# A change to a kernel

A Trainium2 kernel in Tile. Each change is traced through the code before it is run; then its result is given, and at the end why.

## The inputs

From the reference program:

~~~python
D_MODEL = 1024
BATCH = 1
SEQ = 512
DEPTH = 2
HEAD_DIM = 64
EPS = 1e-6
N_BRANCH = 3
CONV_WIDTH = D_MODEL
CONV_KERNEL = 31
RET_HEADS = 4
RET_QK_DIM = D_MODEL // RET_HEADS
RET_V_DIM = 2 * RET_QK_DIM
RET_CHUNK = 128
RET_THETA = 10000.0
ATTN_HEADS = D_MODEL // HEAD_DIM
ATTN_KV_HEADS = 4
ATTN_WINDOW = 128
ATTN_BLOCK = 128
ROPE_THETA = 500000.0
ROPE_DIM = HEAD_DIM // 4
IN_SPLITS = (
    2 * CONV_WIDTH,
    CONV_WIDTH,
    RET_HEADS * RET_QK_DIM,
    RET_HEADS * RET_QK_DIM,
    RET_HEADS * RET_V_DIM,
    RET_HEADS * RET_V_DIM,
    ATTN_HEADS * HEAD_DIM,
    ATTN_KV_HEADS * HEAD_DIM,
    ATTN_KV_HEADS * HEAD_DIM,
    ATTN_HEADS * HEAD_DIM,
    N_BRANCH * D_MODEL,
)
IN_WIDTH = sum(IN_SPLITS)
DEPTH_2 = 1
CHUNK = 64
GM_BLOCK = 128
GM_GROUP_DIM = 128
GM_WIDTH = D_MODEL
GM_GROUPS = GM_WIDTH // GM_GROUP_DIM
HG_DK = 128
HG_DV = 128
HG_HEADS = D_MODEL // 128
HG_KWIDTH = HG_HEADS * HG_DK
HG_WIDTH = HG_HEADS * HG_DV
HG_CHUNK = 16
def setup_inputs(seed=0):
    out = dict(first_inputs(seed))
    for name, value in second_inputs(seed + 1).items():
        if name != "x":
            out[name + "_2"] = value
    return out
def setup_inputs(seed=0):
    import zlib
    import numpy as np
    out = dict(_drawn_inputs(seed))
    spreads = {}
    factors = {'conv_b': 3.066,
     'conv_ln_g': 5.144,
     'conv_ln_b': 5.909,
     'q_norm_g': 8.0,
     'k_norm_g': 8.0,
     'attn_sink': 8.0}
    for name, (base, spread) in spreads.items():
        noise = np.random.default_rng([zlib.crc32(name.encode()), seed]).standard_normal(out[name].shape)
        drawn = base * np.exp(spread * noise) if base else spread * noise
        out[name] = __import__('jax').numpy.asarray(drawn.astype(out[name].dtype))
    for name, factor in factors.items():
        out[name] = (out[name] * factor).astype(out[name].dtype)
    return out
~~~

## The kernel

This version passes the check below. Parts that the changes do not touch are left out, as marked.

~~~python
import math
from contextlib import ExitStack
import numpy as np
import concourse.bass as bass
import concourse.tile as tile
from concourse import mybir
from concourse._compat import with_exitstack
F32 = mybir.dt.float32
F32R = mybir.dt.float32r
I32 = mybir.dt.int32
AF = mybir.ActivationFunctionType
ALU = mybir.AluOpType
AX = mybir.AxisListType
PSUM = bass.MemoryType.PSUM
D = 1024
S = 512
KT = D // 128
NT = S // 128
DFF = 2816
FT = DFF // 128
NSLOT = 69
WB = 3
NBLOCKS = 3808 + 8 * FT + 32
NCHUNK = NBLOCKS // 8
O_GLU, O_CG, O_RQ, O_RK, O_RV, O_RG = 0, 2048, 3072, 4096, 5120, 7168
O_AQ, O_AK, O_AV, O_AG, O_GL = 9216, 10240, 10496, 10752, 11776
U2, V2, Q2, F2, I2, G2, GA2, GB2 = (1024 * i for i in range(8))
CK = {}
_c = 0
for _n, _w in (("ident", 128), ("cos", 512), ("sin", 512), ("diff", 896), ("amask", 384),
               ("acos", 64), ("asin", 64), ("m1", 128), ("m2", 128)):
    CK[_n] = (_c, _w)
    _c += _w
CK_W = _c
VK = {}
# ... lines 36 to 45 left out
VK_W = _c
ALPHA = 2.0 ** 0.25
ALL, HALVES = slice(0, 512), (slice(0, 256), slice(256, 512))
FULL_1, FULL_2 = 2, 3
MC = 6
C_OUT, C_V, C_O = 2 * 156 - 8, 2 * 156, 2 * 156 + 4 + 64 + 16
HOLD = set(range(C_OUT + FULL_1, C_OUT + 8)) | set(range(C_O + FULL_2, C_O + 8))
class Kern:
    def __init__(self, ctx, tc, ap):
        self.tc, self.nc, self.ap = tc, tc.nc, ap
        nc = self.nc
        self.V, self.A, self.T = nc.vector, nc.scalar, nc.tensor
        pool = lambda n, b, **k: ctx.enter_context(tc.tile_pool(name=n, bufs=b, **k))
        self.cp = pool("cp", 1)
        self.sp = pool("sp", NSLOT)
        self.rp = pool("rp", WB)
# ... lines 62 to 77 left out
    def nm(self, p):
        self.n += 1
        return f"{p}{self.n}"
    def slot(self, dt=F32):
        return self.sp.tile([128, 512], dt, tag="s", name=self.nm("s"))
    def small(self, shape, dt=F32, tag="m", bufs=3):
        return self.smp.tile(shape, dt, tag=f"{tag}{shape[1]}", name=self.nm("m"), bufs=bufs)
    def mm(self):
        return self.mmp.tile([128, 512], F32, tag="mm", name=self.nm("pm"))
    def acc(self):
        return self.acp.tile([128, 512], F32, tag="ac", name=self.nm("pa"))
    def misc(self):
        return self.mip.tile([128, 512], F32, tag="mi", name=self.nm("pi"))
    def ck(self, n):
        o, w = CK[n]
        return self.ckt[:, o:o + w]
    def vk(self, n, l=None):
        o, w = VK[(n, l) if l is not None else n]
        return self.vkt[:, o:o + w]
    def _load_raw(self):
        if self.nraw < NCHUNK:
            g = self.nraw
            t = self.rp.tile([128, 1024], F32, tag="raw", name=f"raw{g}")
            self.nc.sync.dma_start(t, self.ap["w"][g])
            self.raw[g] = t
            self.nraw += 1
    def _split_next(self):
# ... lines 105 to 107 left out
        while self.nraw <= c:
            self._load_raw()
        raw = self.raw.pop(c)
        if c in HOLD:
            parts = [self.split(raw[:, i * 512:i * 512 + 512]) for i in range(2)]
            self.hi[c], self.lo[c] = [x[0] for x in parts], [x[1] for x in parts]
        else:
            h = self.hp.tile([128, 1024], F32R, tag="hi", name=f"hi{c}")
            l = self.lp.tile([128, 1024], F32R, tag="lo", name=f"lo{c}")
            self.A.copy(h, raw)
            self.V.tensor_tensor(out=l, in0=raw, in1=h.bitcast(F32), op=ALU.subtract)
            self.hi[c], self.lo[c] = h, l
        self.nsplit += 1
# ... lines 121 to 134 left out
    def mm3(self, out, lh, ll, rh, rl, start, stop):
        T = self.T
        T.matmul(out, lhsT=lh, rhs=rh, start=start, stop=False)
        T.matmul(out, lhsT=lh, rhs=rl, start=False, stop=False)
        T.matmul(out, lhsT=ll, rhs=rh, start=False, stop=stop)
    def fm(self, key, cols, rhs, blocks=None, ts=None):
        ps = self.mm()
        if ts is not None:
            ps = ps[:, 0:ts.stop - ts.start]
        for k, (rh, rl) in enumerate(rhs):
            wh, wl = self.take(key, 128 * k, cols) if blocks is None else blocks[k]
            if ts is not None:
                rh, rl = rh[:, ts], rl[:, ts]
            self.mm3(ps, wh, wl, rh, rl, k == 0, k == len(rhs) - 1)
        return ps
    def tm(self, key, cols, h, halves=False):
        ps = [self.acc() for _ in range(NT)]
        for tiles in ((0, 1), (2, 3)) if halves else (range(NT),):
            for k in range(KT):
                wh, wl = self.take(key, 128 * k, cols, 512)
                hh, hl = h[k]
                for t in tiles:
                    ts = slice(t * 128, t * 128 + 128)
                    self.mm3(ps[t], hh[:, ts], hl[:, ts], wh, wl, k == 0, k == KT - 1)
                if k % 2 == 1 and (k < KT - 1 or 0 in tiles and halves):
                    yield None
        yield ps
    def split(self, src):
        h, l = self.slot(F32R), self.slot(F32R)
        self.A.copy(h, src)
        self.V.tensor_tensor(out=l, in0=src, in1=h.bitcast(F32), op=ALU.subtract)
        return h, l
    def tt(self, out, a, b, op):
        return self.V.tensor_tensor(out=out, in0=a, in1=b, op=op)
    def stt(self, out, a, s, b, op0, op1):
        self.V.scalar_tensor_tensor(out=out, in0=a, scalar=s, in1=b, op0=op0, op1=op1)
    def ts(self, out, a, s1, s2, op0, op1=None):
        if op1 is None:
            self.V.tensor_scalar(out=out, in0=a, scalar1=s1, scalar2=None, op0=op0)
        else:
            self.V.tensor_scalar(out=out, in0=a, scalar1=s1, scalar2=s2, op0=op0, op1=op1)
    def act(self, out, a, f, scale=1.0, bias=0.0, accum=None):
        kw = {} if accum is None else {"accum_out": accum}
        self.A.activation(out, a, f, bias=bias, scale=scale, **kw)
    def rsqrt(self, v, n):
        i = self.small([128, n], I32, tag="i")
        y = self.small([128, n])
        a = self.small([128, n])
        self.ts(i, v.bitcast(I32), 1, None, ALU.logical_shift_right)
        self.ts(y.bitcast(I32), i, -1.0, float(0x5F3759DF), ALU.mult, ALU.add)
        for _ in range(3):
            self.tt(a, y, y, ALU.mult)
            self.stt(a, a, -0.5, v, ALU.mult, ALU.mult)
            self.stt(y, a, 1.5, y, ALU.add, ALU.mult)
        return y
    def token_sums(self, t, ts=slice(0, S)):
        ps = self.misc()
        n = (ts.stop - ts.start) // 128
        for i in range(n):
            o = ts.start + i * 128
            self.T.matmul(ps[:, i:i + 1], lhsT=t[:, o:o + 128], rhs=self.ones[:, 0:1],
                          start=True, stop=True, skip_group_check=True)
        return ps[:, 0:n]
    def spread(self, r):
        n = r.shape[1]
        dg = self.slot()[:, 0:128 * n]
        self.tt(dg.rearrange("p (t m) -> p t m", t=n), self.ck("ident").unsqueeze(1).to_broadcast([128, n, 128]),
                r.unsqueeze(2).to_broadcast([128, n, 128]), ALU.mult)
        ps = self.misc()[:, 0:128 * n]
        self.T.matmul(ps, lhsT=self.ones, rhs=dg, start=True, stop=True)
        return ps
    def var_eps(self, src, n, scale, eps):
        v = self.small([128, n])
        self.ts(v, src, scale, eps, ALU.mult, ALU.add)
        return v
    def sq_add(self, acc, x, ts=slice(0, S)):
        sq = self.slot()
        self.act(sq[:, ts], x[:, ts], AF.Square)
        if acc is None:
            return sq
        self.tt(acc[:, ts], acc[:, ts], sq[:, ts], ALU.add)
        return acc
    def sum_add(self, acc, xs, m, ts=slice(0, S)):
        if m == 1:
            acc = self.slot()
            self.tt(acc[:, ts], xs[0][:, ts], xs[1][:, ts], ALU.add)
        elif m > 1:
            self.tt(acc[:, ts], acc[:, ts], xs[m][:, ts], ALU.add)
        return acc
    def scaled(self, x, g):
        h, l = self.slot(F32R), self.slot(F32R)
        self.act(h, x, AF.Copy, scale=g)
        self.stt(l, x, g, h.bitcast(F32), ALU.mult, ALU.subtract)
        return h, l
    def rms_r(self, acc):
        r = self.rsqrt(self.var_eps(self.token_sums(acc), NT, 1.0 / D, 1e-6), NT)
        self.r = r
        r2 = self.small([128, NT], tag="r2")
        self.tt(r2, r, r, ALU.mult)
        self.r2 = r2
        self.rb = self.spread(r)
    def rms_h(self, xs, g, ks):
        rb, h, late = self.rb, self.h, []
        for k in ks:
            t = self.slot()
            self.stt(t, xs[k], g[:, k:k + 1], rb, ALU.mult, ALU.mult)
            hh, hl = self.slot(F32R), self.slot(F32R)
            self.A.copy(hh, t)
            late.append((hl, t, hh))
            h.append((hh, hl))
            if len(late) > 1:
                self.low(*late[-2])
        self.low(*late[-1])
    def low(self, l, x, h):
        self.tt(l, x, h.bitcast(F32), ALU.subtract)
    def step_ln(self, st, xs, m, ts, eps):
        n = (ts.stop - ts.start) // 128
        if m < MC:
            st["acc"] = self.sum_add(st.get("acc"), xs, m, ts)
            if m < MC - 1:
                return None
            c = self.small([128, n])
            self.ts(c, self.token_sums(st.pop("acc"), ts), 1.0 / (128 * MC), None, ALU.mult)
            cb = self.spread(c)
            q = None
            for k in range(KT):
                self.tt(xs[k][:, ts], xs[k][:, ts], cb, ALU.subtract)
                if k < MC:
                    q = self.sq_add(q, xs[k], ts)
            st["q"] = [q]
            return None
        st["q"].append(self.sq_add(None, xs[m], ts))
        if m < KT - 1:
            return None
        ps = self.misc()
        for i in range(n):
            tok = slice(ts.start + i * 128, ts.start + i * 128 + 128)
            for o, parts in ((0, xs[MC:]), (n, st["q"])):
                for x in parts:
                    self.T.matmul(ps[:, o + i:o + i + 1], lhsT=x[:, tok], rhs=self.ones[:, 0:1], start=x is parts[0],
                                  stop=x is parts[-1], skip_group_check=True)
        d, v, d2 = self.small([128, n]), self.small([128, n]), self.small([128, n])
        self.ts(d, ps[:, 0:n], 1.0 / D, None, ALU.mult)
        self.ts(v, ps[:, n:2 * n], 1.0 / D, eps, ALU.mult, ALU.add)
        self.tt(d2, d, d, ALU.mult)
        self.tt(v, v, d2, ALU.subtract)
        r = self.rsqrt(v, n)
        db = self.spread(d)
        for k in range(KT):
            self.tt(xs[k][:, ts], xs[k][:, ts], db, ALU.subtract)
        return self.spread(r)
    def ln_h(self, xs, rb, g, b, ts, h):
        late = []
        for k in range(KT):
            t = xs[k][:, ts]
            self.stt(t, t, g[:, k:k + 1], rb, ALU.mult, ALU.mult)
            if len(h) == k:
                h.append((self.slot(F32R), self.slot(F32R)))
            hh, hl = h[k][0][:, ts], h[k][1][:, ts]
            self.act(hh, t, AF.Identity, bias=b[:, k:k + 1])
            late.append((hl, t, b[:, k:k + 1], hh.bitcast(F32), ALU.add, ALU.subtract))
            if k > 0:
                self.stt(*late[k - 1])
        self.stt(*late[-1])
    def unit(self):
        for _ in range(self.bg_rate):
            if self.bg is None:
                return
            try:
                next(self.bg)
            except StopIteration:
                self.bg = None
    def drain(self):
        while self.bg is not None:
            try:
                next(self.bg)
            except StopIteration:
                self.bg = None
    def go(self, *gens):
        for g in gens:
            for _ in g:
                self.unit()
    def weave(self, dense, core, nd=1):
        dl, cl = True, True
        while dl or cl:
            for _ in range(nd):
                if dl:
                    try:
                        next(dense)
                        self.unit()
                    except StopIteration:
                        dl = False
            if cl:
                try:
                    next(core)
                except StopIteration:
                    cl = False
    def conv_ab(self, l, ms):
        for m in ms:
            pb = self.fm(("w_in", l), O_GLU + D + m * 128, self.h)
            t = self.slot()
            self.act(t, pb, AF.Tanh, scale=0.5)
            yield
            pa = self.fm(("w_in", l), O_GLU + m * 128, self.h)
            v = self.slot()
            self.stt(v, t, 1.0, pa, ALU.add, ALU.mult)
            self.cv.append(v)
            yield
    def conv_taps(self, l):
        dw = self.small([128, 248], tag="dw", bufs=1)
        self.ts(dw, self.vk("dw", l), 0.5, None, ALU.mult)
        cb = self.vk("conv_b", l)
        ys, acc = [], None
        for m in range(KT):
            v = self.cv[m]
            self.cv[m] = None
            y = self.slot()
            self.ts(y, v, dw[:, m * 31 + 15:m * 31 + 16], cb[:, m:m + 1], ALU.mult, ALU.add)
            yield
            for k in range(31):
# ... lines 355 to 366 left out
        for _ in range(3):
            yield
        ps = self.token_sums(acc)
        m_ = self.small([128, NT])
        self.ts(m_, ps, 1.0 / D, None, ALU.mult)
        for _ in range(3):
            yield
        mb = self.spread(m_)
        sq = None
        for k in range(KT):
            self.tt(ys[k], ys[k], mb, ALU.subtract)
            sq = self.sq_add(sq, ys[k])
            yield
        for _ in range(3):
            yield
        r = self.rsqrt(self.var_eps(self.token_sums(sq), NT, 1.0 / D, 1e-6), NT)
        for _ in range(3):
            yield
        rb = self.spread(r)
        g, b = self.vk("ln_g", l), self.vk("ln_b", l)
        for k in range(KT):
            y = ys[k]
            self.tt(y, y, rb, ALU.mult)
            self.ts(y, y, g[:, k:k + 1], b[:, k:k + 1], ALU.mult, ALU.add)
            t = self.slot()
# ... lines 392 to 395 left out
    def conv_gate(self, l):
        self.yc = []
        for k in range(KT):
            ps = self.fm(("w_in", l), O_CG + k * 128, self.h)
            t, y = self.slot(), self.slot()
            self.act(t, ps, AF.Tanh, scale=0.5)
            self.stt(t, t, 1.0, ps, ALU.add, ALU.mult)
            self.stt(y, self.cy[k], 0.25, t, ALU.mult, ALU.mult)
            self.cy[k] = None
            self.yc.append(self.split(y))
            yield
    def branch_out(self, l, i, key, ys):
        bg = self.hbg
        for m in range(KT):
# ... lines 410 to 415 left out
            for k in range(n):
                wh, wl = self.take(key, 128 * k, m * 128)
                rh, rl = ys[k]
                self.mm3(ps, wh, wl, rh, rl, k == 0, k == n - 1)
                if k % 8 == 7 and k < n - 1:
                    yield
            if self.first_branch:
# ... lines 423 to 428 left out
            yield
        self.first_branch = False
    def ret_table(self, l, hd):
        df = self.ck("diff")
        e = self.ep.tile([128, 896], F32, tag="e", name=self.nm("e"))
        u = self.ep.tile([128, 896], F32, tag="e", name=self.nm("e"))
        self.ts(e, df, 0.0, self.lg[:, hd:hd + 1], ALU.max, ALU.mult)
        self.ts(u, df, 0.0, self.nlg[:, 4 + hd:5 + hd], ALU.min, ALU.mult)
        self.tt(e, e, u, ALU.add)
        self.act(e, e, AF.Exp)
        return e
    def ret_rot(self, l, off):
        cos, sin = self.ck("cos"), self.ck("sin")
        p1 = self.fm(("w_in", l), off, self.h)
        a, b = self.slot(), self.slot()
# ... lines 444 to 449 left out
        self.tt(d, p2, cos, ALU.mult)
        self.tt(a, a, c, ALU.subtract)
        last = self.tt(b, b, d, ALU.add)
        self.rotated = [self.split(a), self.split(b)]
        self.last = last
        yield
    def ret_qk(self, l, hd):
        yield from self.ret_rot(l, O_RQ + hd * 256)
        q = self.rotated
        yield from self.ret_rot(l, O_RK + hd * 256)
        self.rqk[hd] = (q, self.rotated)
        with self.tc.issue_after(self.last.ins):
            self.retE[hd] = self.ret_table(l, hd)
    def ret_v(self, l, hd):
        for ps in self.tm(("w_in", l), O_RV + hd * 512, self.h):
            if ps is not None:
                self.rv[hd] = [self.split(p) for p in ps]
            yield
    def ret_gate(self, l, hd):
        for m in range(4):
            ps = self.fm(("w_in", l), O_RG + hd * 512 + m * 128, self.h)
            t = self.slot()
            self.act(t, ps, AF.Tanh, scale=0.5)
            self.stt(t, t, 1.0, ps, ALU.add, ALU.mult)
            self.rg.append(t)
            yield
    def ret_core(self, hd):
        q, k = self.rqk.pop(hd)
        v = self.rv.pop(hd)
        e = self.retE.pop(hd)
        o = [self.acc() for _ in range(NT)]
        prev = None
        for j in range(NT + 1):
            cur = None
            if j < NT:
                ps = self.misc()
                js = slice(j * 128, j * 128 + 128)
                for x in range(2):
                    self.mm3(ps, k[x][0][:, js], k[x][1][:, js], q[x][0], q[x][1], x == 0, x == 1)
                a = self.slot()
                self.stt(a, ps, 1.0 / 16.0, e[:, 384 - 128 * j:896 - 128 * j], ALU.mult, ALU.mult)
                cur = self.split(a)
            if prev is not None:
                for i in range(NT):
                    si = slice(i * 128, i * 128 + 128)
                    self.mm3(o[i], prev[0][:, si], prev[1][:, si], v[j - 1][0], v[j - 1][1], j == 1, j == NT)
            prev = cur
            yield
        st = self.small([128, 4 * 6], tag="st")
        mv = self.small([128, 8], tag="mv")
        on = []
# ... lines 501 to 504 left out
        for i in range(NT):
            self.V.bn_stats(out=st[:, 6 * i:6 * i + 6], in_=on[i])
            self.V.bn_aggr(out=mv[:, 2 * i:2 * i + 2], in_=st[:, 6 * i:6 * i + 6])
        mvr = mv.rearrange("p (t s) -> p t s", s=2)
        var = self.small([128, NT])
        self.ts(var.unsqueeze(2), mvr[:, :, 1:2], 1e-6, None, ALU.add)
        r = self.rsqrt(var, NT)
        nb = self.small([128, NT])
        self.stt(nb.unsqueeze(2), mvr[:, :, 0:1], -1.0, r.unsqueeze(2), ALU.mult, ALU.mult)
        for t in range(NT):
            self.act(on[t], on[t], AF.Identity, scale=r[:, t:t + 1], bias=nb[:, t:t + 1])
        yield
        for m in range(4):
            ps = self.misc()
            for i in range(NT):
                self.T.transpose(ps[:, i * 128:i * 128 + 128], on[i][:, m * 128:m * 128 + 128], self.ck("ident"))
            y = self.rg.pop(0)
            self.stt(y, y, 0.5, ps, ALU.mult, ALU.mult)
            self.yr.append(y)
            yield
    def att_norm(self, ps, w, g, out, raw):
        nh = w // 64
        ss = self.small([128, NT * nh], tag="ss")
        for t in range(NT):
# ... lines 529 to 533 left out
            self.tt(x[:, 0:w].rearrange("p (h d) -> p h d", d=64), ps[t][:, 0:w].rearrange("p (h d) -> p h d", d=64),
                    g.unsqueeze(1).to_broadcast([128, nh, 64]), ALU.mult)
            out.append(x)
        yield
        by_t = lambda x: x.rearrange("p (t h) -> p t h", t=NT)
        if raw:
            self.tt(by_t(ss), by_t(ss), self.r2.unsqueeze(2).to_broadcast([128, NT, nh]), ALU.mult)
        r = self.rsqrt(self.var_eps(ss, NT * nh, 1.0 / 64, 1e-6), NT * nh)
        if raw:
            self.tt(by_t(r), by_t(r), self.r.unsqueeze(2).to_broadcast([128, NT, nh]), ALU.mult)
        yield
        cos, sin = self.ck("acos"), self.ck("asin")
        for t in range(NT):
            x = out[t][:, 0:w].rearrange("p (h d) -> p h d", d=64)
            self.tt(x, x, r[:, t * nh:t * nh + nh].unsqueeze(2).to_broadcast([128, nh, 64]), ALU.mult)
            a, b = self.small([128, 128], tag="ra", bufs=1), self.small([128, 128], tag="rb", bufs=1)
            av = a[:, 0:nh * 16].rearrange("p (h d) -> p h d", d=16)
            bv = b[:, 0:nh * 16].rearrange("p (h d) -> p h d", d=16)
            ct = cos[:, t * 16:t * 16 + 16].unsqueeze(1).to_broadcast([128, nh, 16])
            s0 = sin[:, t * 16:t * 16 + 8].unsqueeze(1).to_broadcast([128, nh, 8])
            s1 = sin[:, t * 16 + 8:t * 16 + 16].unsqueeze(1).to_broadcast([128, nh, 8])
            self.tt(av, x[:, :, 0:16], ct, ALU.mult)
            self.tt(bv[:, :, 0:8], x[:, :, 8:16], s0, ALU.mult)
# ... lines 557 to 559 left out
    def att_T(self, xs, p):
        ps = self.misc()
        for t in range(NT):
            self.T.transpose(ps[:, t * 128:t * 128 + 128], xs[t][:, p * 128:p * 128 + 128], self.ck("ident"))
        return self.split(ps)
    def att_kv(self, l, xg, xs):
        for ps in self.tm(("w_in", l), O_AK, xg):
            if ps is None:
                yield
        self.rms_h(xs, self.vk("norm_g", l), range(KT // 2))
        self.av = []
        for i in range(2):
            h, lo = self.slot(F32R), self.slot(F32R)
            for j in range(2):
                t = 2 * i + j
                c = slice(j * 256, j * 256 + 256)
                r = self.r[:, t:t + 1]
                self.act(h[:, c], ps[t][:, 256:512], AF.Copy, scale=r)
                self.stt(lo[:, c], ps[t][:, 256:512], r, h[:, c].bitcast(F32), ALU.mult, ALU.subtract)
            self.av.append((h, lo))
        ks = []
        nrm = self.att_norm(ps, 256, self.vk("kg", l), ks, True)
        next(nrm)
        yield
        self.pending = self.att_kT(nrm, ks)
    def att_kT(self, nrm, ks):
        yield from nrm
        self.kT = []
        for p in range(2):
            self.kT.append(self.att_T(ks, p))
            yield
    def att_q(self, l, g):
        key = ("aq", l)
        for ps in self.tm(key, g * 512, self.h):
            if ps is None:
                yield
        qs = []
        nrm = self.att_norm(ps, 512, self.vk("qg", l), qs, False)
        next(nrm)
        yield
        self.pending = self.att_qT(nrm, qs)
    def att_qT(self, nrm, qs):
        yield from nrm
        qT = []
        for p in range(4):
            qT.append(self.att_T(qs, p))
            yield
        self.qT = qT
    def att_gate(self, l, g):
        sg = []
        for p in range(4):
            ps = self.fm(("ag", l), g * 512 + p * 128, self.h)
            t = self.slot()
            self.act(t, ps, AF.Tanh, scale=0.5)
            self.stt(t, t, 1.0, ps, ALU.add, ALU.mult)
            sg.append(t)
            yield
        self.asg = sg
    def att_core(self, l, g):
# ... lines 619 to 623 left out
        for it in range(len(iters) + 2):
            if 0 <= it - 2:
                n, hb = iters[it - 2]
                pt = s2.pop(it - 2)
                hs = slice(hb * 64, hb * 64 + 64)
                ps = self.misc()
                for x, (jb, ph, pl) in enumerate(pt):
                    c = (jb % 2) * 256 + g * 128
                    vh, vl = av[jb // 2]
                    self.mm3(ps, vh[:, c:c + 128], vl[:, c:c + 128], ph, pl, x == 0, x == len(pt) - 1)
                ns = slice(n * 128, n * 128 + 128)
                for p in range(4):
                    self.stt(ya[p][hs, ns], sg[p][hs, ns], 0.5, ps[hs, p * 128:p * 128 + 128], ALU.mult, ALU.mult)
            if 0 <= it - 1 < len(iters):
                n, hb = iters[it - 1]
                pr = s1.pop(it - 1)
                j0 = max(0, n - 1)
                pt = []
                for x in range(min(NT, n + 2) - j0):
                    ps = self.misc()
                    for p in range(4):
                        self.T.transpose(ps[:, p * 128:p * 128 + 128], pr[p][:, x * 128:x * 128 + 128],
                                         self.ck("ident"))
                    h, lo = self.split(ps)
                    pt.append((j0 + x, h, lo))
                s2[it - 1] = pt
            if it < len(iters):
                n, hb = iters[it]
                hs = slice(hb * 64, hb * 64 + 64)
                j0, j1 = max(0, n - 1) * 128, min(NT, n + 2) * 128
                w = j1 - j0
                m0 = 128 if n == 0 else 0
                mask = self.ck("amask")[:, m0:m0 + w]
                rm = self.small([128, 4], tag="rm")
                rs = self.small([128, 4], tag="rs")
                hh = 8 * g + 4 * hb
                sps = []
                for p in range(4):
                    ps = self.acc()
                    qh, ql = qT[p]
                    ns = slice(n * 128, n * 128 + 128)
                    self.mm3(ps[:, 0:w], qh[hs, ns], ql[hs, ns], kT[0][hs, j0:j1], kT[1][hs, j0:j1], True, True)
                    self.V.tensor_tensor_reduce(out=ps[:, 0:w], in0=ps[:, 0:w], in1=mask, scale=1.0, scalar=-3.0e38,
                                                op0=ALU.add, op1=ALU.max, accum_out=rm[:, p:p + 1])
# ... lines 668 to 689 left out
    def run_pending(self):
        g, self.pending = self.pending, None
        yield from g
    def layer(self, l, xs, acc, xg):
        A = self.vk
# ... lines 695 to 698 left out
        xs = acc = xg = None
# ... lines 700 to 712 left out
        self.rqk, self.rv, self.retE = {}, {}, {}
        self.merged, self.first_branch = [], True
        kpost = self.run_pending()
        self.weave(self.att_q(l, 0), kpost)
# ... lines 717 to 732 left out
            def dense(hd=hd):
                yield from self.ret_gate(l, hd)
                if hd < 3:
                    yield from self.ret_qk(l, hd + 1)
# ... lines 737 to 752 left out
        xs = []
# ... lines 754 to 758 left out
        if l == 0:
            acc, xg = None, []
            for m in range(KT):
# ... lines 762 to 764 left out
                xg.append(self.scaled(x, self.vk("norm_g", 1)[:, m:m + 1]))
                acc = self.sq_add(acc, x)
                self.nc.sync.dma_start(self.xd[m], x)
            return xs, acc, xg
# ... lines 769 to 771 left out
    def by_halves(self, key, full, mg, xs, g, b, h):
        todo = [(m, ALL) for m in range(full)] + [(m, ts) for ts in HALVES for m in range(full, KT)]
        blocks, st = {}, {}
        for m, ts in todo:
            if m not in blocks:
                blocks[m] = [self.take(key, 128 * k, m * 128) for k in range(KT)]
            ps = self.fm(None, None, mg, blocks[m], ts)
            x = xs[m][:, ts]
            self.stt(x, ps, 0.5, x, ALU.mult, ALU.add)
            for hs in HALVES if ts is ALL else (ts,):
                rb = self.step_ln(st.setdefault(hs.start, {}), xs, m, hs, 1e-5)
                if rb is not None:
                    self.ln_h(xs, rb, g, b, hs, h)
    def load2(self, name):
        t = [self.slot(), self.slot()]
        for i in range(2):
            self.nc.sync.dma_start(t[i], self.ap["c2_" + name][i])
        return t
    def gelu2(self, z):
        w = self.slot()
        self.act(w, z, AF.Square)
        self.ts(w, w, 0.044715, 1.0, ALU.mult, ALU.add)
        self.tt(w, w, z, ALU.mult)
        self.act(w, w, AF.Tanh, scale=math.sqrt(2.0 / math.pi))
        self.stt(w, w, 1.0, z, ALU.add, ALU.mult)
        return w
    def tmproj(self, off, bias, post, groups, halves=False):
        for g in groups:
            for ps in self.tm("w_in_2", off + g * 512, self.h, halves and g == 0):
                if ps is not None:
                    for t in range(NT):
                        z = self.slot()
                        self.tt(z, ps[t], bias[g], ALU.add)
                        post(g, t, z)
                yield
    def gm_norm(self, gv):
        gg, gb = self.load2("gm_g"), self.load2("gm_b")
        self.vn = {}
        for t in range(NT):
            st = self.small([128, 12], tag="st")
            mv = self.small([128, 2], tag="mv")
            for g in range(2):
                self.V.bn_stats(out=st[:, 6 * g:6 * g + 6], in_=gv[g, t])
            self.V.bn_aggr(out=mv, in_=st)
            var = self.small([128, 1])
            self.ts(var, mv[:, 1:2], 4e-5, None, ALU.add)
            r = self.rsqrt(var, 1)
            for g in range(2):
                x = gv.pop((g, t))
                self.ts(x, x, mv[:, 0:1], r, ALU.subtract, ALU.mult)
                self.tt(x, x, gg[g], ALU.mult)
                self.tt(x, x, gb[g], ALU.add)
                self.vn[g, t] = x
                yield
    def gm_u(self):
# ... lines 827 to 829 left out
        for c in range(KT):
# ... lines 831 to 833 left out
            u = self.gelu2(z)
            mx = self.misc()
            cs = slice((c % 4) * 128, (c % 4) * 128 + 128)
            for n in range(NT):
                self.T.matmul(mx[:, n * 128:n * 128 + 128], lhsT=self.vn[c // 4, n][:, cs], rhs=wS[c // 4][:, cs],
                              start=True, stop=True, skip_group_check=True)
            t = self.slot()
            self.tt(t.rearrange("p (n t) -> p n t", n=NT), mx.rearrange("p (n t) -> p n t", n=NT),
                    bs[c // 4][:, cs].unsqueeze(1).to_broadcast([128, NT, 128]), ALU.add)
            self.stt(t, u, 0.5, t, ALU.mult, ALU.mult)
            self.ya2.append(self.split(t))
            yield
    def hg_lb(self):
        lb = self.vk("lb")
        m, e = self.small([128, 8], tag="q"), self.small([128, 16], tag="q")
        self.tt(m, lb[:, 0:8], lb[:, 8:16], ALU.max)
        self.tt(e[:, 0:8], lb[:, 0:8], m, ALU.subtract)
        self.tt(e[:, 8:16], lb[:, 8:16], m, ALU.subtract)
        self.act(e, e, AF.Exp)
        self.tt(m, e[:, 0:8], e[:, 8:16], ALU.add)
        self.V.reciprocal(out=m, in_=m)
# ... lines 855 to 877 left out
    def hg_q(self, hd):
        b, hb = self.vk("b_in"), self.hb
        ps = self.fm("w_in_2", Q2 + hd * 128, self.h)
        z, t = self.slot(), self.slot()
        self.act(z, ps, AF.Identity, bias=b[:, 16 + hd:17 + hd])
        self.act(t, ps, AF.Tanh, scale=0.5, bias=hb[:, 16 + hd:17 + hd])
        self.stt(z, t, 1.0, z, ALU.add, ALU.mult)
        self.hq[hd] = z
        yield
    def hg_core(self, hd):
        V = self.V
        k, f, q = self.hk[hd], self.hf[hd], self.hq.pop(hd)
        self.hk[hd] = self.hf[hd] = None
        b = self.slot()
        V.tensor_tensor_scan(out=b, data0=self.scanm, data1=f, initial=0.0, op0=ALU.mult, op1=ALU.add)
        ch = lambda x: x.rearrange("p (c k) -> p c k", k=16)
        P, E, M = (self.slot() for _ in range(3))
        self.tt(ch(E), ch(b)[:, :, 15:16].to_broadcast([128, 32, 16]), ch(b), ALU.subtract)
        self.act(P, b, AF.Exp)
        self.act(M, b, AF.Exp, scale=-1.0)
# ... lines 898 to 904 left out
        d1 = self.small([128, 16], tag="d1")
        self.tt(d1.unsqueeze(2), d0[:, :, 0, :], d0[:, :, 1, :], ALU.mult)
        d1r = d1.rearrange("p (c h) -> p c h", h=2)
        d2 = self.small([128, 8], tag="d2")
        self.tt(d2.unsqueeze(2), d1r[:, :, 0:1], d1r[:, :, 1:2], ALU.mult)
        d2r = d2.rearrange("p (c h) -> p c h", h=2)
        d3 = self.small([128, 4], tag="d3")
        self.tt(d3.unsqueeze(2), d2r[:, :, 0:1], d2r[:, :, 1:2], ALU.mult)
        yield
        m1, m2 = (self.ck(x).unsqueeze(1).to_broadcast([128, NT, 128]) for x in ("m1", "m2"))
        bl = lambda x: x.rearrange("p (n t) -> p n t", n=NT)
        def scores(x):
            ps = self.acc()
            for t in range(NT):
                ts = slice(t * 128, t * 128 + 128)
                self.T.matmul(ps[:, ts], lhsT=x[:, ts], rhs=qd[:, ts], start=True, stop=True, skip_group_check=True)
            return ps
        sc, s2 = self.slot(), self.slot()
# ... lines 923 to 925 left out
        x = pr(ke, 16)[:, :, 0, :]
        self.tt(x, x, d0[:, :, 1, :].to_broadcast([128, 16, 16]), ALU.mult)
        x = pr(qd, 16)[:, :, 1, :]
        self.tt(x, x, d0[:, :, 0, :].to_broadcast([128, 16, 16]), ALU.mult)
        yield
        ps = scores(ke)
        for a in (0, 64):
            V.tensor_copy(bl(sc)[a:a + 32, :, a + 32:a + 64], bl(ps)[a:a + 32, :, a + 32:a + 64])
        x = pr(ke, 32)[:, :, 0, :]
        self.tt(x, x, d1r[:, :, 1:2].to_broadcast([128, 8, 32]), ALU.mult)
        x = pr(qd, 32)[:, :, 1, :]
        self.tt(x, x, d1r[:, :, 0:1].to_broadcast([128, 8, 32]), ALU.mult)
        yield
        ps = self.misc()
        for t in range(NT):
            o = t * 128
            self.T.matmul(ps[0:64, t * 64:t * 64 + 64], lhsT=ke[:, o:o + 64], rhs=qd[:, o + 64:o + 128],
                          start=True, stop=True, skip_group_check=True)
        V.tensor_copy(bl(sc)[0:64, :, 64:128], ps[0:64, 0:256].rearrange("p (n t) -> p n t", n=NT))
        x = pr(ke, 64)[:, :, 0, :]
        self.tt(x, x, d2r[:, :, 1:2].to_broadcast([128, 4, 64]), ALU.mult)
        x = pr(qd, 64)[:, :, 1, :]
        self.tt(x, x, d2r[:, :, 0:1].to_broadcast([128, 4, 64]), ALU.mult)
        yield
        ps = self.misc()
        for t in range(NT):
            ts = slice(t * 128, t * 128 + 128)
            self.T.transpose(ps[:, ts], ke[:, ts], self.ck("ident"))
        kEt = self.slot()
        self.A.copy(kEt, ps)
        es = slice((hd % 4) * 128, (hd % 4) * 128 + 128)
        iv = [self.hv[hd // 4, t][:, es] for t in range(NT)]
        us = self.misc()
        for t in range(NT - 1):
            ts = slice(t * 128, t * 128 + 128)
            self.T.matmul(us[:, ts], lhsT=kEt[:, ts], rhs=iv[t], start=True, stop=True, skip_group_check=True)
        st = self.slot()
        V.tensor_copy(st[:, 128:256], us[:, 0:128])
        for j in range(1, NT - 1):
            ts = slice(j * 128 + 128, j * 128 + 256)
            self.stt(st[:, ts], st[:, j * 128:j * 128 + 128], d3[:, j:j + 1], us[:, j * 128:j * 128 + 128],
                     ALU.mult, ALU.add)
        yield
        o = self.misc()
        for t in range(NT):
            ts = slice(t * 128, t * 128 + 128)
            self.T.matmul(o[:, ts], lhsT=iv[t], rhs=sc[:, ts], start=t == 0, stop=False, skip_group_check=True)
        for j in range(1, NT):
            js = slice(128 * j, 128 * j + 128)
            self.T.matmul(o[:, js], lhsT=st[:, js], rhs=qd[:, js], start=False, stop=j == NT - 1, skip_group_check=True)
        sq, os_ = self.slot(), self.slot()
        self.act(sq, o, AF.Square)
# ... lines 978 to 981 left out
        yield
        self.ts(hss[:, hd % 2 * 4:hd % 2 * 4 + 4], self.token_sums(sq), 1.0 / 128, 1e-6, ALU.mult, ALU.add)
        self.ho[hd] = (os_, hss)
    def hg_g(self, h0):
        b, hb, og = self.vk("b_in"), self.hb, self.vk("hg_g")
        r = self.rsqrt(self.ho[h0][1], 8)
        for hd in (h0, h0 + 1):
            ps = self.fm("w_in_2", G2 + hd * 128, self.h)
# ... lines 990 to 993 left out
            c = hd % 2 * 4
            rb = self.spread(r[:, c:c + 4])
            o = self.ho.pop(hd)[0]
            self.stt(o, o, og[:, hd:hd + 1], rb, ALU.mult, ALU.mult)
            self.stt(o, o, 0.5, z, ALU.mult, ALU.mult)
            self.yb2[hd] = self.split(o)
# ... lines 1000 to 1015 left out
    def block2(self, h):
        V = self.V
# ... lines 1018 to 1024 left out
        def post_v(g, t, z):
            gv[g, t] = self.gelu2(z)
        self.go(self.tmproj(V2, bv, post_v, range(2), True))
        bv = None
        self.hv = {}
        bi = self.load2("b_i")
        def post_i(g, t, z):
            self.hv[g, t] = z
# ... lines 1033 to 1047 left out
        self.yb2 = [None] * KT
        wa = self.out2(GA2, "w_a_2", self.ya2, True)
        for c in range(KT):
            self.act(self.hf[c], self.hf[c], AF.Ln)
        self.go(self.hg_q(0), self.hg_q(1))
        def dense(p):
            for hd in range(2 * p + 2, min(2 * p + 4, KT)):
                yield from self.hg_q(hd)
            for _ in range(4):
                next(wa)
                yield
            if p > 0:
                yield from self.hg_g(2 * p - 2)
# ... lines 1061 to 1066 left out
        ys, self.yb2 = self.yb2, None
        self.go(self.out2(GB2, "w_b_2", ys, False))
        ys = None
        mg = Late([lambda y=y: self.split(y) for y in self.merged])
        self.merged = None
        xs = []
# ... lines 1073 to 1105 left out
            self.stt(b, t, 0.5, b, ALU.mult, ALU.add)
            base.append(b)
        pw = None
        hid = []
        for f in range(FT):
            pg = self.fm("w_ffn_gate_2", f * 128, h1)
            t, s = self.slot(), self.slot()
            self.act(t, pg, AF.Tanh, scale=0.5)
            self.stt(s, t, 1.0, pg, ALU.add, ALU.mult)
            pu = self.fm("w_ffn_up_2", f * 128, h1)
            self.stt(s, s, 0.5, pu, ALU.mult, ALU.mult)
            hid.append(self.split(s))
        h1 = None
        g, b = self.vk("ln2_g"), self.vk("ln2_b")
        for ts in HALVES:
            st = {}
            for m in range(KT):
                ps = self.fm("w_ffn_down_2", m * 128, hid, None, ts)
                x = base[m][:, ts]
                self.tt(x, x, ps, ALU.add)
                rb = self.step_ln(st, base, m, ts, 1e-5)
            for k in range(KT):
                x = base[k][:, ts]
                self.stt(x, x, g[:, k:k + 1], rb, ALU.mult, ALU.mult)
                self.act(x, x, AF.Identity, bias=b[:, k:k + 1])
                self.nc.sync.dma_start(self.ap["out"][k][:, ts], x)
    def weave_gen(self, a, b):
        gens = [a, b]
        while gens:
            for g in list(gens):
                try:
                    next(g)
                except StopIteration:
                    gens.remove(g)
                yield
    def weave2(self, dense, core):
        dl = cl = True
        while dl or cl:
            for _ in range(2):
                if dl:
                    try:
                        next(dense)
                        self.unit()
                    except StopIteration:
                        dl = False
            for _ in range(3):
                if cl:
                    try:
                        next(core)
                    except StopIteration:
                        cl = False
    def run(self):
        nc = self.nc
        self.ones = self.cp.tile([128, 128], F32, name="ones")
        self.V.memset(self.ones, 1.0)
        first = self.small([128, 1], tag="first", bufs=1)
        self.act(first, self.ones[:, 0:1], AF.Exp)
        self.vkt = self.cp.tile([128, VK_W], F32, name="vkt")
        o, w = VK["norm_g", 0]
        nc.sync.dma_start(self.vkt[:, o:o + w], self.ap["vk"][:, o:o + w])
        xs = [self.slot() for _ in range(KT)]
        for k in range(KT):
            nc.sync.dma_start(xs[k], self.ap["xT"][k])
            if k in (0, 2, 5):
                self._load_raw()
        self.ckt = self.cp.tile([128, CK_W], F32, name="ckt")
        o, w = CK["ident"]
        nc.sync.dma_start(self.ckt[:, o:o + w], self.ap["ck"][:, o:o + w])
        o, w = VK["norm_g", 0]
        nc.sync.dma_start(self.vkt[:, o + w:], self.ap["vk"][:, o + w:])
        o, w = CK["ident"]
        nc.sync.dma_start(self.ckt[:, o + w:], self.ap["ck"][:, o + w:])
        self.xd = self.dp.tile([KT, 128, 512], F32, name="xd")
        self.xsrc = self.ap["xT"]
        acc, xg = None, []
        for k in range(KT):
            xg.append(self.scaled(xs[k], self.vk("norm_g", 0)[:, k:k + 1]))
            acc = self.sq_add(acc, xs[k])
        xs, acc, xg = self.layer(0, xs, acc, xg)
        self.block2(self.layer(1, xs, acc, xg))
        assert self.pos == NBLOCKS, self.pos
class Late:
    def __init__(self, fs):
        self.fs, self.got = fs, []
    def __len__(self):
        return len(self.fs)
    def __getitem__(self, i):
        while len(self.got) < min(i + 3, len(self.fs)):
            n = len(self.got)
            self.got.append(self.fs[n]())
            self.fs[n] = None
        return self.got[i]
    def __iter__(self):
        for i in range(len(self)):
            yield self[i]
@with_exitstack
def emit(ctx: ExitStack, tc: tile.TileContext, ap, plan):
    k = Kern(ctx, tc, ap)
    k.run()
    plan.extend(k.plan)
def shape_constants():
    f = np.float32
    a = np.zeros((128, CK_W), f)
    def put(n, v):
        o, w = CK[n]
        a[:, o:o + w] = v
    put("ident", np.eye(128, dtype=f))
    half = 128
    inv = f(10000.0) ** (-np.arange(half, dtype=f) / f(half))
    ang = (np.arange(S, dtype=f)[None, :] * inv[:, None]).astype(np.float64)
    put("cos", np.cos(ang))
# ... lines 1217 to 1230 left out
def kernel(**inputs):
    import concourse.bacc as _bacc
    from concourse.bass_utils import run_bass_kernel_spmd as _run
    x = {k: np.asarray(v) for k, v in inputs.items()}
    nc = _bacc.Bacc("TRN2", target_bir_lowering=False, num_devices=1)
    arrays, ap = {}, {}
    def inp(name, arr=None, shape=None):
        if arr is not None:
            arrays[name] = np.ascontiguousarray(arr)
            shape = arr.shape
        ap[name] = nc.dram_tensor(name, tuple(shape), F32, kind="ExternalInput").ap()
    inp("xT", x["x"][0].T.reshape(KT, 128, S))
    inp("pT", x["p_2"][0, 0].T.reshape(2, 128, S))
    inp("ck", shape_constants())
    vk = np.zeros((128, VK_W), np.float32)
    def put(key, v):
        o, w = VK[key]
        vk[:, o:o + w] = v
# ... lines 1249 to 1266 left out
    def wide(v):
        return np.broadcast_to(v.reshape(2, 1, 512), (2, 128, 512))
# ... lines 1269 to 1276 left out
    ap["out"] = nc.dram_tensor("out", (KT, 128, S), F32, kind="ExternalOutput").ap()
    plan = []
    with tile.TileContext(nc) as tc:
        emit(tc, ap, plan)
    mats = {}
# ... lines 1282 to 1302 left out
~~~

## The check

Each version is built for the chip and then run in the instruction-level simulator with its race detector on. The run must end, and the outputs must be finite and agree with the reference within bounds. A version can fail by a data race, a semaphore race, a deadlock, NaN or inf, wrong values, a read of memory that it has not written, or a refusal by the build. The simulator fills memory that was never written with NaN and refuses most reads of bytes that still belong to an earlier tile. Tile gives a tile its slot at its first write; tiles of one tag take their slots in the order in which the code first writes them, while other ready work may be reordered; a deadlock over slots is found when the kernel is built. The race detector takes semaphore waits and drains, with what follows from them, as order. Queue order serves between TensorE's matmuls and transposes, except in the row-tile case below; on another engine it does not order a compute instruction's write after an earlier compute instruction's read, whatever the distance. It also counts as data races, when nothing orders them, two engines on one PSUM bank and 32-partition quadrant, reads included; two matmuls from different row tiles of one tiling mode into one bank and quadrant; and two Pool instructions in which different Q7 cores both read or both write the same 16 partitions, the cores being counted from each operand's start partition. A wait on an engine's compute instruction covers its earlier compute instructions. Most reads of SBUF or PSUM bytes last written under another tensor's name are refused, padding included.

## Change 1, to the kernel above

~~~diff
--- before.py
+++ after.py
@@ -198,7 +198,7 @@
     def spread(self, r):
         n = r.shape[1]
         dg = self.slot()[:, 0:128 * n]
-        self.tt(dg.rearrange("p (t m) -> p t m", t=n), self.ck("ident").unsqueeze(1).to_broadcast([128, n, 128]),
+        self.dg = self.tt(dg.rearrange("p (t m) -> p t m", t=n), self.ck("ident").unsqueeze(1).to_broadcast([128, n, 128]),
                 r.unsqueeze(2).to_broadcast([128, n, 128]), ALU.mult)
         ps = self.misc()[:, 0:128 * n]
         self.T.matmul(ps, lhsT=self.ones, rhs=dg, start=True, stop=True)
@@ -253,36 +253,39 @@
             st["acc"] = self.sum_add(st.get("acc"), xs, m, ts)
             if m < MC - 1:
                 return None
-            c = self.small([128, n])
-            self.ts(c, self.token_sums(st.pop("acc"), ts), 1.0 / (128 * MC), None, ALU.mult)
-            cb = self.spread(c)
+            cb = self.acc()[:, 0:128 * n]
+            self.T.matmul(cb, lhsT=self.mean, rhs=st.pop("acc")[:, ts], start=True, stop=True)
             q = None
             for k in range(KT):
                 self.tt(xs[k][:, ts], xs[k][:, ts], cb, ALU.subtract)
                 if k < MC:
                     q = self.sq_add(q, xs[k], ts)
-            st["q"] = [q]
+            st["q"], st["ps"] = q, self.acc()
             return None
-        st["q"].append(self.sq_add(None, xs[m], ts))
-        if m < KT - 1:
+        ps = st["ps"]
+        last = m == KT - 1
+        self.col_sums(ps, 0, n, xs[m], ts, m == MC, last)
+        if not last:
+            st["q"] = self.sq_add(st["q"], xs[m], ts)
             return None
-        ps = self.misc()
-        for i in range(n):
-            tok = slice(ts.start + i * 128, ts.start + i * 128 + 128)
-            for o, parts in ((0, xs[MC:]), (n, st["q"])):
-                for x in parts:
-                    self.T.matmul(ps[:, o + i:o + i + 1], lhsT=x[:, tok], rhs=self.ones[:, 0:1], start=x is parts[0],
-                                  stop=x is parts[-1], skip_group_check=True)
+        self.col_sums(ps, n, n, st["q"], ts, True, False)
+        self.col_sums(ps, n, n, self.sq_add(None, xs[m], ts), ts, False, True)
         d, v, d2 = self.small([128, n]), self.small([128, n]), self.small([128, n])
         self.ts(d, ps[:, 0:n], 1.0 / D, None, ALU.mult)
+        db = self.spread(d)
+        self.tt(d2, d, d, ALU.mult)
         self.ts(v, ps[:, n:2 * n], 1.0 / D, eps, ALU.mult, ALU.add)
-        self.tt(d2, d, d, ALU.mult)
         self.tt(v, v, d2, ALU.subtract)
-        r = self.rsqrt(v, n)
-        db = self.spread(d)
-        for k in range(KT):
-            self.tt(xs[k][:, ts], xs[k][:, ts], db, ALU.subtract)
-        return self.spread(r)
+        rb = self.spread(self.rsqrt(v, n))
+        with self.tc.issue_after(self.dg.ins):
+            for k in range(KT):
+                self.tt(xs[k][:, ts], xs[k][:, ts], db, ALU.subtract)
+        return rb
+    def col_sums(self, ps, o, n, x, ts, start, stop):
+        for i in range(n):
+            c = ts.start + i * 128
+            self.T.matmul(ps[:, o + i:o + i + 1], lhsT=x[:, c:c + 128], rhs=self.ones[:, 0:1], start=start, stop=stop,
+                          skip_group_check=True)
     def ln_h(self, xs, rb, g, b, ts, h):
         late = []
         for k in range(KT):
@@ -1158,6 +1161,8 @@
         nc = self.nc
         self.ones = self.cp.tile([128, 128], F32, name="ones")
         self.V.memset(self.ones, 1.0)
+        self.mean = self.cp.tile([128, 128], F32, name="mean")
+        self.V.memset(self.mean, 1.0 / (128 * MC))
         first = self.small([128, 1], tag="first", bufs=1)
         self.act(first, self.ones[:, 0:1], AF.Exp)
         self.vkt = self.cp.tile([128, VK_W], F32, name="vkt")
~~~

### Trace

1. The hunks in order.
- `spread`: the result of the `dg` multiply is stored in `self.dg`; operands are unchanged.
- `step_ln`, m = MC-1: the token-sum path to `cb` (misc bank, small `c`, then `spread`) becomes one matmul with `self.mean` into an `acc()` tile. `st["q"]` becomes a single tile and `st["ps"]` a second `acc()` tile.
- `step_ln`, m = 6 and 7: the sums go through `col_sums` into `st["ps"]`, columns 0..n-1 for values and n..2n-1 for squares. The square of xs[6] is added into `st["q"]`.
- `step_ln`, tail: `spread(d)` moves before the rsqrt, d2 is computed before v, and the eight subtractions of `db` sit under `issue_after(self.dg.ins)` after the final `spread`.
- `col_sums`: a new helper, one matmul per token block.
- `run`: a new `mean` tile [128,128] F32 in pool `cp`, memset to 1/768.

2. `self.dg`. `tt` returns `self.V.tensor_tensor(...)`, and `ret_rot` already keeps such a result, with `ret_qk` using `self.last.ins`. In `step_ln` the last spread called before the block is the one for `rb`, so `self.dg` is a VectorE instruction on the queue of the subtractions. The name exists before its use.

3. `cb`. Is the mean right? `acc` holds xs[0]+...+xs[5] over `ts`. The matmul gives, for every output partition, the sum over 128 partitions times 1/(128*6). The old path gave the same number: a token sum times 1/768, broadcast by `spread`. lhsT is [128,128], rhs is [128,256] F32, and the output is 256 fp32 columns, 1024 bytes, inside one bank. It is one group with start and stop both True. `mean` is written in `run` by `self.V.memset(self.mean, 1.0 / (128 * MC))` ahead of every reader. It adds 512 bytes per partition. Legal and correct.

4. Acc slots. Can `cb` plus `st["ps"]` run out? `__init__` is partly left out, but `tm` keeps four `acc()` tiles live at once, so at least four exist. In `by_halves` the todo list first runs m below `full` (2 or 3) for both halves, then half 0 for m up to 7, then half 1. Thus the m = 5 allocations of half 1 come after half 0 has finished. `cb` is last read by the eight subtractions, `ps` by the ops on `d` and `v`. `fm` uses the `mm` pool. No cycle follows.

5. Small tiles. With n = 2, `d`, `d2`, `v`, and rsqrt's `y` and `a` share tag m2 with 3 bufs. First writes now come as d, d2, v, y, a. `y` needs the release of d or d2; d's readers are the dg multiply of `spread(d)` and the d2 multiply, both written earlier. `a` needs d2 gone, whose last reader is `self.tt(v, v, d2, ALU.subtract)`, also earlier. These close without a cycle.

6. Misc slots and the new edge. Could `db` and `rb` lock each other if misc had a single slot? The subtractions wait on `self.dg`, an SBUF write that needs r and a slot. They do not wait on the matmul of `rb`. So `db` could be released first, and the matmul of `rb` could then take its bank. No deadlock in either case. `rb` is read in `ln_h`, which multiplies after the subtractions by data dependence on xs.

7. `col_sums`, by hand for half 0: ts = 0..256, n = 2.
m = 6: `self.col_sums(ps, 0, n, xs[m], ts, m == MC, last)` has start=True, stop=False.
- i = 0: matmul on ps[:, 0:1] with start=True writes S6(tok 0..127) and sets the bit of column 0.
- i = 1: matmul on ps[:, 1:2] with start=True. The Trainium skill, PSUM page, states that such a matmul clears the written bits of the whole 2 KiB bank in the quadrants it writes, not only of its own columns. The output has 128 partitions, so all four quadrants are cleared. Column 0 keeps its data but its bit is now clear. The bit of column 1 is set.
m = 7: start=False, stop=True.
- i = 0: the bit of column 0 is clear, so S7 overwrites S6. Column 0 ends as S7, not S6+S7.
- i = 1: the bit is set, so column 1 becomes S6+S7.

8. Did the removed loop have the same exposure? It ran for each i and each o through all `parts` before the next column, with start on the first part and stop on the last. Each column's group was complete before the next start cleared the bits, and cleared bits leave finished data readable. The new order leaves the groups of columns 0 and 1 open together in one bank. Independent evidence for the bank-wide rule stands in `hg_core`: `start=t == 0` for column block 0 only, the other blocks relying on cleared bits to overwrite. `skip_group_check=True` keeps a group check from speaking here.

9. Squares, columns 2 and 3. `self.col_sums(ps, n, n, st["q"], ts, True, False)`: i = 0 starts on column 2, then i = 1 starts on column 3 and clears the bit of column 2. The clear does not alter the data of columns 0 and 1, whose groups are over. The next call, with start=False, finds column 2 clear and overwrites it with the sum of xs[7] squared. Column 3 adds properly. `st["q"]` itself holds the squares of xs[0..6] and is right: q covers k < 6 and xs[6] is added at m = 6.

10. Effect. For the first 128 tokens of each half, `v` starts from the squares of one block of 128 features instead of eight, scaled by 1/1024. The variance is then roughly an eighth of the true one, so r is roughly 2.8 times too big; `d` also lacks S6. Is it finite? (sum x7)^2 over 128 values is at most 128 times the sum of squares, so S7²/1024² stays below the square sum over 1024. v remains positive with eps and rsqrt stays finite. The last normalisation in `block2` calls the same `step_ln(st, base, m, ts, 1e-5)` and writes its result to `out`, so the wrong scale reaches the output directly for tokens 0..127 and 256..383.

11. Ordering. The matmuls of `col_sums` share TensorE and full-height operands, so there is one row tile. VectorE reads `ps` only for `d` and `v`, after writes that Tile tracks. The square of xs[7] is a separate slot read by its matmuls. The subtraction of `db` from xs[7] follows the reads by square and matmul, also tracked. No race shows.

12. Weighing. Steps 2 to 6 and 11 close. Steps 7 and 9 give lost partial sums on every schedule, since TensorE writes land in issue order and the accumulating matmuls come after both starts. The loss raises no error, stays finite, and is large in the output of the final normalisation. The forecast is finite wrong values.

Verdict before the run: it gives wrong values (chance of passing: 3 in 100).

### Result

The version produced NaN or inf.

~~~text
NonfiniteError: dt.float32@s2461_18567_set:[[512, 128], [1, 512]]_acted has 16 nonfinite elements, 0.0244140625%
~~~

## Trying a fix

Steps 7 and 9 name the fault: partial sums lost in `ps`. Their oversized scale enters block2 through `by_halves`; a later whole-slot activation, likely `AF.Ln` or `AF.Exp` in the forget-gate path, then yields the 16 nonfinite of 65536 elements in s2461. One start per bank is needed.

~~~diff
--- before.py
+++ after.py
@@ -269,5 +269,5 @@
             st["q"] = self.sq_add(st["q"], xs[m], ts)
             return None
-        self.col_sums(ps, n, n, st["q"], ts, True, False)
+        self.col_sums(ps, n, n, st["q"], ts, False, False)
         self.col_sums(ps, n, n, self.sq_add(None, xs[m], ts), ts, False, True)
         d, v, d2 = self.small([128, n]), self.small([128, n]), self.small([128, n])
@@ -285,5 +285,5 @@
         for i in range(n):
             c = ts.start + i * 128
-            self.T.matmul(ps[:, o + i:o + i + 1], lhsT=x[:, c:c + 128], rhs=self.ones[:, 0:1], start=start, stop=stop,
+            self.T.matmul(ps[:, o + i:o + i + 1], lhsT=x[:, c:c + 128], rhs=self.ones[:, 0:1], start=start and i == 0, stop=stop,
                           skip_group_check=True)
     def ln_h(self, xs, rb, g, b, ts, h):
~~~

Only the first xs[6] matmul of a half now starts. It clears the whole bank, so columns 1 to 3 overwrite at their first write and all later parts add. `hg_core` already relies on this. A scheduler that moved another column's matmul ahead of that start would undo this, but all of them write one bank of one tile, and Tile gives two such TensorE instructions queue order. No slot count changes. A second fault hidden behind the nonfinite values remains possible. Chance of passing: 88 in 100.

The patched version passed the check.

The run confirms that with one start per bank the nonfinite output is gone and the outputs agree with the reference. It does not test the two hunks apart, nor the route to the nonfinite tile: the try's "enters block2 through `by_halves`" rests on left-out calls and should have been marked likely, as its activation was. The try's "One start per bank is needed" is too strict: finishing each column's group before the next start, as the removed loop did, also serves. The patch cures the fault and gives up nothing of the change; it was not run on a chip. It needs the starting matmul to stay first of its half's `col_sums` matmuls in the TensorE queue, and Tile's queue order for matmuls into one bank of one tile keeps it there. No other printed place needs the mend.

## Why change 1 failed

The Trainium skill's PSUM page gives the rule: a start matmul clears the written bits of its whole bank in the quadrants it writes, and keeps the data. A chip would lose the same sums, by that page (not run).

The trace in hindsight. Steps 7 and 9 found the lost sums correctly. Step 10's "v remains positive with eps and rsqrt stays finite" holds for the variance and the rsqrt alone. Step 10 stopped short: it followed the bad factor only to the final normalisation. The constants `C_OUT = 2 * 156 - 8` and `FULL_1` in `HOLD`, beside `FULL_2`, point to a likely second use of the split halves, at the end of layer 1, whose result `self.block2(self.layer(1, xs, acc, xg))` passes on.

Printed lines in `block2` and `hg_core` take a logarithm of the gate, scan it, and take `AF.Exp` with `scale=-1.0`. With an fp32 limit near e^88, an average logarithm below about -5.5 over 16 tokens overflows, if the left-out `scanm` restarts the scan every 16 tokens, as the views with `k=16` suggest. Step 10's "roughly 2.8 times" also assumes that each block of 128 features carries equal energy; a token whose last block is small gets a larger factor. Step 12's "stays finite" and its forecast of finite wrong values were false: they took step 10's bound for the whole kernel. The patched version passed, so the rest of the change was sound under this check.

To carry over. When accumulation groups share a PSUM bank and quadrant, finish each group before the next start. If they must interleave, give them different banks, or keep their columns disjoint and allow one start, on the first matmul there. When a normalisation factor comes out wrong, follow it into every later logarithm and exponential before calling the result finite.
